# A change to a kernel

A Trainium2 kernel in raw Bass. Each change is traced through the code before it is run; then its result is given, and at the end why.

## The inputs

From the reference program:

~~~python
D_MODEL = 1024
BATCH = 1
SEQ = 1024
DEPTH = 2
N_MIXERS = 2
N_LRU_LAYERS = (DEPTH + N_MIXERS - 1) // N_MIXERS
N_RWKV_LAYERS = DEPTH // N_MIXERS
D_RNN = 1280
LRU_BLOCKS = 10
LRU_BLOCK = D_RNN // LRU_BLOCKS
CONV_WIDTH = 4
LRU_C = 8.0
LRU_MIN_RAD = 0.9
LRU_MAX_RAD = 0.999
RW_HEAD = 64
RW_HEADS = D_MODEL // RW_HEAD
LORA_DECAY = 64
LORA_AAA = 64
LORA_MV = 32
LORA_GATE = 160
N_SHIFT_MIX = 6
RW_GN_EPS = 64e-5
D_FF = ((8 * D_MODEL // 3 + 255) // 256) * 256
D_PLE = 256
RMS_EPS = 1e-6
_first_inputs = first_inputs
_narrow_inputs = first_inputs
DEPTH_2 = 1
CONV_WIDTH_2 = D_MODEL
CONV_SIZE = 31
SSM_WIDTH = D_MODEL // 2
SSM_GROUP = 16
SSM_GROUPS = SSM_WIDTH // SSM_GROUP
SSM_STATE = 64
DT_MIN = 0.001
DT_MAX = 0.1
LN_EPS = 1e-5
IN_SPLITS = (2 * CONV_WIDTH_2, CONV_WIDTH_2, SSM_WIDTH, SSM_WIDTH, D_MODEL, D_MODEL)
IN_WIDTH = sum(IN_SPLITS)
IN_OFFSETS = [int(v) for v in np.cumsum(IN_SPLITS)[:-1]]
_drawn_inputs = setup_inputs
def setup_inputs(seed=0):
    out = dict(first_inputs(seed))
    for name, value in second_inputs(seed + 1).items():
        if name != "x":
            out[name + "_2"] = value
    return out
def setup_inputs(seed=0):
    import zlib
    import numpy as np
    out = dict(_drawn_inputs(seed))
    spreads = {}
    factors = {'conv_b_2': 5.302,
     'conv_ln_gain_2': 3.648,
     'conv_ln_bias_2': 8.0,
     'ssm_lambda_re_2': 64.0,
     'ssm_lambda_im_2': 40.872,
     'ssm_log_dt_2': 44.208,
     'ssm_b_re_2': 57.296,
     'ssm_b_im_2': 58.672,
     'ssm_c_re_2': 58.928,
     'ssm_c_im_2': 56.64,
     'b_ssm_glu_2': 61.1,
     'post_norm_gain_2': 3.592}
    for name, (base, spread) in spreads.items():
        noise = np.random.default_rng([zlib.crc32(name.encode()), seed]).standard_normal(out[name].shape)
        drawn = base * np.exp(spread * noise) if base else spread * noise
        out[name] = jnp.asarray(drawn.astype(out[name].dtype))
    for name, factor in factors.items():
        out[name] = (out[name] * factor).astype(out[name].dtype)
    return out
~~~

## The kernel

This version passes the check below. Parts that the changes do not touch are left out, as marked.

~~~python
import numpy as np
import concourse.bass as bass
from concourse import mybir
from contextlib import ExitStack
P = 128
T = 1024
HALF = 512
D = 1024
DT = D // P
RNN = 1280
RT = RNN // P
FF = 2816
# ... lines 13 to 20 left out
CHUNK = 64
HEAD = 64
# ... lines 23 to 58 left out
def build(nc, A, out, stop=None, start=None):
# ... lines 60 to 63 left out
    with ctx:
# ... lines 65 to 112 left out
        H = sb("H", [P, DT, T])
# ... lines 114 to 125 left out
        def after(name, n):
            s = sig(name)
            return s.sem, s.at(n)
        def tick(name, by=1):
            return sig(name).sem, by
# ... lines 131 to 144 left out
        class Flow:
# ... lines 146 to 166 left out
            def extra(self, bank=None):
                if bank is None:
                    bank = self.next_bank
# ... lines 170 to 192 left out
            def hi(self, act, upto):
                while self.next_hi <= min(upto, len(self.strips) - 1):
                    n = self.next_hi
                    act.wait_ge(*after(*self.came[n]))
                    if n in self.scaled:
                        act.wait_ge(*after("w_scaled", self.scaled.index(n) + 1))
                    if n >= 3:
                        act.wait_ge(*after("w_mm", n - 2))
                    act.activation(self.slot(whi, n), self.raw[n], ACT.Copy).then_inc(*tick("w_hi"))
# ... lines 202 to 212 left out
            def half(self, turn, h):
                return ps[self.bank_of[turn]][:, h, :]
# ... lines 215 to 218 left out
            def out(self, turn):
                return tick(f"ps_out_{self.bank_of[turn]}")
# ... lines 221 to 311 left out
        class Fast:
# ... lines 313 to 400 left out
            def bank(self, q, j):
# ... lines 402 to 406 left out
        class FastOperand:
# ... lines 408 to 422 left out
            def part(self, act, i, j):
                m, h = {0: (j, 0), 1: (j + 4, 0), 4: (j + 4, 1)}[i]
                act.activation(self.lr[i][:, j, :], H[:, m, h * HALF:(h + 1) * HALF], ACT.Identity, scale=pcol(self.gain, m))\
                   .then_inc(*tick("n_raw"))
            def high(self, act, i, j):
                act.wait_ge(*{0: after("n_raw", j + 1), 1: after("n_raw", 2 * j + 5), 4: after("n_raw", 2 * j + 6),
                              2: after("n_t", j + 1), 3: after("n_t", 2 * j + 6)}[i])
                act.activation(self.hx[i][:, j, :], self.lr[i][:, j, :], ACT.Copy).then_inc(*tick("n_hi"))
            def high_whole(self, act, i):
                act.wait_ge(*after("n_t", 16 if i == 6 else 20))
                act.activation(self.hx[i][:, :, :], self.lr[i][:, :, :], ACT.Copy).then_inc(*tick("n_hi"))
# ... lines 434 to 499 left out
        class LateOperand(FastOperand):
            HI = {0: (1, 2), 2: (2, 2), 1: (9, 1)}
            WHOLE = {4: 13, 5: 14, 3: 15, 6: 16}
            def part(self, act, i, j):
                m, h = {0: (j, 0), 1: (j + 4, 0), 4: (j + 4, 1)}[i]
                act.activation(self.lr[i][:, j, :], H[:, m, h * HALF:(h + 1) * HALF], ACT.Identity, scale=pcol(self.gain, m))\
                   .then_inc(*tick("n_raw"))
            def high(self, act, i, j):
                act.wait_ge(*{0: after("n_raw", j + 1), 1: after("n_raw", j + 5), 2: after("n_t", j + 1)}[i])
                act.activation(self.hx[i][:, j, :], self.lr[i][:, j, :], ACT.Copy).then_inc(*tick("n_hi"))
            def high_whole(self, act, i):
                act.wait_ge(*(after("n_raw", 12) if i == 4 else after("n_t", {5: 8, 3: 12, 6: 16}[i])))
                act.activation(self.hx[i][:, :, :], self.lr[i][:, :, :], ACT.Copy).then_inc(*tick("n_hi"))
# ... lines 513 to 547 left out
        class FastFeed:
            FIRST = (0, 2, 1, 3, 4, 5, 6)
            def __init__(self, W, l, fast, X, Z, lr, room):
                self.W, self.l, self.fast, self.X, self.Z, self.lr = W, l, fast, X, Z, lr
                self.p, self.ph, self.pl_, self.gate, self.up, self.g = room
                w_in, w_out = A[f"ffn_in{l}"], A[f"ffn_out{l}"]
# ... lines 554 to 584 left out
            def emit(self, block, tail, ahead=3):
                W, X, Z, fast, lr = self.W, self.X, self.Z, self.fast, self.lr
# ... lines 587 to 589 left out
                e, s, hx, lx, units = fast.e, fast.s, fast.hx, fast.lx, fast.units
# ... lines 591 to 594 left out
                def part(t, v, i):
                    return t[i][:, 0:FAST_GROUPS[v - 1][1], :]
# ... lines 597 to 605 left out
                def _(sp):
                    def load_x(v, i):
# ... lines 608 to 613 left out
                        sp.dma_start(part(lr, v, i), HX[v - 1, i, :, 0:FAST_GROUPS[v - 1][1], :]).then_inc(*tick(f"x7_in_{i}", 16))
# ... lines 615 to 651 left out
                def _(act):
# ... lines 653 to 664 left out
                    def high(v, i):
                        act.wait_ge(*after(f"x7_in_{i}", 16 * v))
                        act.activation(part(hx, v, i), part(lr, v, i), ACT.Copy).then_inc(*tick("x7_hi"))
# ... lines 668 to 724 left out
                    act.activation(ph, p, ACT.Copy).then_inc(*tick("p_hi"))
# ... lines 726 to 742 left out
                def _(dve):
                    def wide(h):
                        return X.rms[:, h * HALF:(h + 1) * HALF].unsqueeze(1).to_broadcast([P, 2, HALF])
                    def gates(q, h):
# ... lines 747 to 753 left out
                        dve.tensor_tensor(g[:, :, h, :], fast.bank(q, 1 if h == 0 else 2), e[:, :, :], ALU.add).then_inc(*W.out(t))
# ... lines 755 to 769 left out
                    def hidden(q):
                        t = fast.turns[q][0]
                        dve.wait_ge(*after("w_mm", units[q][6] + 1))
                        dve.tensor_tensor(e[:, :, :], fast.bank(q, 0), wide(0), ALU.mult).then_inc(*W.out(t))
# ... lines 774 to 785 left out
                    def add_first(q, h):
                        t, o = fast.turns[q][1 if h == 0 else 2], rows(q, 0, h)
                        dve.wait_ge(*after("w_mm", units[q][1 if h == 0 else 4] + 1))
                        dve.tensor_tensor(o, fast.bank(q, 1 if h == 0 else 2), o, ALU.add).then_inc(*W.out(t))
# ... lines 790 to 799 left out
                    def add_last(q):
                        t, o = fast.turns[q][0], rows(q, 1, 0)
                        dve.wait_ge(*after("w_mm", units[q][6] + 1))
                        dve.tensor_tensor(o, fast.bank(q, 0), o, ALU.add).then_inc(*W.out(t))
# ... lines 804 to 859 left out
                    for m in range(DT):
# ... lines 861 to 863 left out
                        Z.scaled(dve, t, at_gate[m]).then_inc(*W.out(W.turn_of[at_gate[m]]))
# ... lines 865 to 923 left out
        class SsmPrepare:
# ... lines 925 to 977 left out
            def step(self, act):
                act.wait_ge(*after("sp_in", 48))
                act.activation(self.v["dt"][:, :], self.lam[:, 2, :], ACT.Exp).then_inc(*tick("sp_dt"))
# ... lines 981 to 986 left out
            def states_out_of(self, act, c):
# ... lines 988 to 991 left out
                act.activation(self.two[:, :, :].rearrange("p z n -> p (z n)"), W.flat(turn), ACT.Copy).then_inc(*W.out(turn))
# ... lines 993 to 1010 left out
            def on_vector(self, dve):
# ... lines 1012 to 1014 left out
                V = {n: t[:, :] for n, t in v.items()}
# ... lines 1016 to 1029 left out
                def angles():
# ... lines 1031 to 1044 left out
                    dve.tensor_scalar(V["th"], V["th"], PI, -PI, ALU.min, ALU.max).then_inc(*tick("sp_angle"))
# ... lines 1046 to 1190 left out
        class TimeMixIn:
# ... lines 1192 to 1246 left out
            def part(self, pe, n, turn, tiles, xs, signal):
                self.W.enter(pe, turn)
                for i, (j, (h_, l_)) in enumerate(zip(tiles, xs)):
                    for wp, xp in ((whi, h_), (whi, l_), (wlo, h_)):
                        for h in range(2):
                            mm = pe.matmul(self.W.half(turn, h), wp[n % 3][:, j, :], xp[:, h * HALF:(h + 1) * HALF],
                                           start=(i == 0 and wp is whi and xp is h_), stop=(i == len(xs) - 1 and wp is wlo))
                mm.then_inc(*tick(signal))
            def emit(self, block, last_read):
# ... lines 1256 to 1289 left out
                def _(sp):
# ... lines 1291 to 1316 left out
                    def store_first_pair(m):
                        for i, (name, j) in enumerate((("ks", 0), ("aa", 2), ("rr", 1), ("ab", 3))):
                            sp.wait_ge(*after("op_q", 4 * m + i + 1))
                            src = r_tile(m) if name == "rr" else L[name](m % 2)
                            sp.dma_start(scan.ops[:, m, j, :], src[:, 0:2 * CHUNK]).then_inc(*tick("scan_in_b", 16))
# ... lines 1322 to 1414 left out
                def _(act):
                    def x_high(z, k, src):
                        act.wait_ge(*x_free(z, k))
                        act.activation(xh[:, k, :], src, ACT.Copy).then_inc(*tick("tm_hi"))
# ... lines 1419 to 1435 left out
                    def moved(j):
# ... lines 1437 to 1440 left out
                        act.activation(qt[:, LEAD1:LEAD1 + T], W.flat(W.turn_of[n]), ACT.Copy).then_inc(*W.out(W.turn_of[n]))
                        W.hi(act, n + 3)
                    def hidden(j):
                        p = pre[j % 2]
                        act.wait_ge(*W.freed(W.turn_of[at_lora[2 * j + 1]]))
                        if j == 0:
                            act.activation(p[0:HEAD, :], p[0:HEAD, :], ACT.Tanh).then_inc(*tick("lora_act"))
# ... lines 1448 to 1450 left out
                        act.activation(hid[j][0], p, ACT.Copy).then_inc(*tick("lora_hi"))
                    def put(key, turn, dst):
# ... lines 1453 to 1455 left out
                        act.wait_ge(*after("w_mm", at[key] + 1))
                        act.activation(stage[j % 3], W.flat(turn), ACT.Copy).then_inc(*W.out(turn))
                        act.wait_ge(*W.freed(turn))
                        act.dma_start(dst, in_pairs(stage[j % 3])).then_inc(*tick(f"tm_out_{j % 3}", 16))
                    def put_gate(j):
# ... lines 1461 to 1464 left out
                        act.activation(gates_kept[j], W.flat(turn), ACT.Copy).then_inc(*W.out(turn))
                    def key_out(m):
# ... lines 1467 to 1474 left out
                        act.activation(L["ks"](z), W.flat(turn), ACT.Copy).then_inc(*W.out(turn))
# ... lines 1476 to 1492 left out
                    def powers(m):
# ... lines 1494 to 1497 left out
                        act.activation(pex[:, z, :, 1:1 + CHUNK], by_chunk(L["ss"](z)), ACT.Exp, scale=-DECAY).then_inc(*tick("op_p"))
                        act.wait_ge(*after("op_p", m + 1))
                        act.activation(L["ss"](z), L["ss"](z), ACT.Exp, scale=DECAY).then_inc(*tick("op_pi"))
                        act.activation(pc[:, m, :], pex[:, z, :, CHUNK], ACT.Copy).then_inc(*tick("op_pc"))
# ... lines 1502 to 1568 left out
                def _(dve):
# ... lines 1570 to 1630 left out
                    def finish(m):
# ... lines 1632 to 1645 left out
                        dve.tensor_tensor(by_chunk(rr), by_chunk(rr), pex[:, z, :, 1:1 + CHUNK], ALU.mult).then_inc(*tick("op_q"))
# ... lines 1647 to 1682 left out
                    dve.memset(reset[:, 0:T:CHUNK], 0.0).then_inc(*tick("op_consts"))
# ... lines 1684 to 1712 left out
        def first_layer():
            PART = (5, 5)
            with ExitStack() as c:
# ... lines 1716 to 1762 left out
                X = Operand(W, 0, "norm_mix0", xh, xl, rms[:, 0, :], rms[:, 1, :])
                Y = FastOperand(W, "norm_ffn0", fh, fl, fr, ftmp[:, :], rms[:, 0, :], rms[:, 1, :])
                Z = Operand(W, 1, "norm_ple0", zh, zl, rms[:, 0, :], up[:, :], gate[:, :], rms[:, 1, :])
# ... lines 1766 to 1794 left out
                with nc.Block() as block:
# ... lines 1796 to 1818 left out
                    def _(pe):
# ... lines 1820 to 1828 left out
                        def part(j, count):
                            pe.wait_ge(*after("y_lo", count - 1))
                            W.all_but_last(pe, at_out[j][:2], parts[j])
                            pe.wait_ge(*after("y_lo", count))
                            W.last(pe, at_out[j][:2], parts[j])
                            for n in at_out[j][2:]:
                                W.whole(pe, n, parts[j])
# ... lines 1836 to 1857 left out
                        part(1, RT)
                    @block.scalar
                    def _(act):
# ... lines 1861 to 1873 left out
                        def y_high(n):
# ... lines 1875 to 1877 left out
                            act.activation(ys[n][0], raw_y[n], ACT.Copy).then_inc(*tick("y_hi"))
# ... lines 1879 to 1914 left out
                        for m, s in enumerate(at_out[1]):
                            W.hi(act, s + 3)
                            act.wait_ge(*W.freed(W.turn_of[s]))
                            if m < 4:
                                Y.part(act, 0, m)
# ... lines 1920 to 1922 left out
                            else:
                                j = m - 4
                                Y.part(act, 1, j)
                                Y.part(act, 4, j)
# ... lines 1927 to 2085 left out
                F.passed()
                fast.passed()
                Y.passed()
                M.passed()
                prepare.passed()
                tail.passed()
                W.passed()
                operands_passed(2)
        @stage
        def rwkv_scan(QD, pc, o, room):
# ... lines 2096 to 2108 stand in the diff
            def half(e):
                return slice(e * HEAD, (e + 1) * HEAD)
            def by_m(t):
                return t.unsqueeze(1).to_broadcast([P, DT, CHUNK])
            def part(t, l, b):
# ... lines 2114 to 2119 stand in the diff
                c, l = n - STEPS[j][0], STEPS[j][1]
                return (c, l) if chunk(c) else None
            def before(n, j):
                return step(n, j - 1) if j > 0 else step(n - 1, 4)
            PERIODS = range(NC + 3)
            order, turned_order = {}, {}
            for n in PERIODS:
                for j in range(5):
                    if step(n, j) is not None:
# ... lines 2129 to 2138 stand in the diff
                incs.append(by)
            def claim_score(n):
                for h in range(2):
                    for e in range(2):
                        claim(("score", n, h, e))
            def claim_time(p, name):
# ... lines 2145 to 2168 stand in the diff
                t = turn[key]
                if t >= RING:
                    pe.wait_ge(*after(f"ring_{t % RING}", used(t)))
            def out(key):
                return tick(f"ring_{turn[key] % RING}")
            def gone(key):
                t = turn[key]
                return after(f"ring_{t % RING}", used(t) + incs[t])
            with nc.Block() as block:
                @block.sync
                def _(sp):
# ... lines 2180 to 2195 left out
                    for p in range(PAIRS):
                        if p + 1 < PAIRS:
                            load(p + 1, AT, 2, "ops_in_ar", after("pe_score", 4 * p + 4))
                            load(p + 1, BT, 2, "ops_in_bk", after("pe_time", 3 * p + 2))
                            load(p + 1, VT, 1, "ops_in_v", after("pe_time", 3 * p + 3))
# ... lines 2201 to 2204 left out
                def _(pe):
                    def score(n):
                        x = ops[:, :, :, (n % 2) * CHUNK:(n % 2 + 1) * CHUNK]
                        for h in range(2):
# ... lines 2209 to 2217 left out
                            for m in range(4 * h, 4 * h + 4):
                                for z, src in enumerate((BT, KT)):
                                    for e in range(2):
                                        r = half(1 - e if z == 0 else e)
                                        mm = pe.matmul(four[place(("score", n, h, e))][r, m - 4 * h, :].rearrange("p (j t) -> p j t", j=2),
# ... lines 2223 to 2225 left out
                    def in_time(p, name):
                        pe.wait_ge(*after("sc_const", 64))
                        if p >= 1:
                            pe.wait_ge(*after("ops_in_v" if name == "V" else "ops_in_bk", 16 * p))
                        for e in range(2):
                            enter(pe, ("time", p, name, e))
                        for m in range(DT):
                            for e in range(2):
                                mm = pe.transpose(eight[place(("time", p, name, e))][:, m, :],
                                                  ops[half(e), m, TURNED[name], :], seye[half(e), :])
                        mm.then_inc(*tick("pe_time"))
                    def inverse(w, x):
                        if x is not None:
                            cx, lx = x
                            ix = order[x]
                            pe.wait_ge(*after("sc_W", ix + 1))
                            if ix >= 2:
                                pe.wait_ge(*after("sc_XX", ix - 1))
                        if w is not None:
                            cw, lw = w
                            iw = order[w]
                            if lw == 0:
                                pe.wait_ge(*after("sc_turned", 2 * cw + 2))
                            else:
                                pe.wait_ge(*after("sc_XT", 2 * turned_order[cw, lw - 1] + 2))
                            pe.wait_ge(*after("sc_NT", iw + 1))
# ... lines 2252 to 2264 stand in the diff
                    def zed(n):
                        a = n % 2
                        pe.wait_ge(*gone(("score", n, 1, 1)))
                        pe.wait_ge(*gone(("time", n // 2, "V", 1)))
                        pe.wait_ge(*after("at_in", 16 * (n // 2 + 1)))
                        pe.wait_ge(*after("sc_S", n + 1))
                        enter(pe, ("Z", n))
                        for m in range(DT):
                            for e in range(2):
                                pe.matmul(eight[place(("Z", n))][half(e), m, :], G[half(e), n % 4, e, m, 0:CHUNK], UV[half(e), n % 4, e, m, :],
                                          start=True, stop=False)
                            for e in range(2):
                                mm = pe.matmul(eight[place(("Z", n))][half(e), m, :], at[half(e), m, a * CHUNK:(a + 1) * CHUNK], S[half(e), a, m, :],
                                               start=False, stop=True)
                        mm.then_inc(*tick("pe_Z"))
                    def u_step(n):
                        pe.wait_ge(*after("sc_XX", order[n, LEVELS - 1] + 1))
                        pe.wait_ge(*gone(("Z", n)))
                        enter(pe, ("U", n))
                        for m in range(DT):
                            for e in range(2):
                                mm = pe.matmul(eight[place(("U", n))][half(1 - e), m, :], XX[half(e), n % 4, 0, m, :], Z[half(e), n % 2, m, :],
                                               start=True, stop=True)
# ... lines 2288 to 2294 stand in the diff
                                mm = pe.matmul(eight[place(("S", n))][half(e), m, :], BK[:, n % 4, e, m, :], UV[:, n % 4, e, m, :],
                                               start=True, stop=True)
                        mm.then_inc(*tick("pe_S"))
                    def out_of_state(n):
                        a = n % 2
                        enter(pe, ("y", n))
                        pe.wait_ge(*after("rt_in", 16 * (n // 2 + 1)))
                        pe.wait_ge(*after("sc_S", n + 1))
                        for m in range(DT):
                            for e in range(2):
                                mm = pe.matmul(eight[place(("y", n))][half(e), m, :], S[half(e), a, m, :], rt[half(e), m, a * CHUNK:(a + 1) * CHUNK],
                                               start=(m == 0), stop=False, skip_group_check=True)
                        mm.then_inc(*tick("pe_ys"))
                    def out_of_scores(n):
                        pe.wait_ge(*gone(("U", n)))
                        for m in range(DT):
                            for e in range(2):
                                mm = pe.matmul(eight[place(("y", n))][half(e), m, :], UV[:, n % 4, e, m, :],
# ... lines 2313 to 2318 stand in the diff
                            if n - 3 < NC - 1:
                                state(n - 3)
                            out_of_scores(n - 3)
                        inverse(step(n, 1), before(n, 1))
# ... lines 2323 to 2344 stand in the diff
                        if w is None:
                            return
                        c, l = w
                        i = order[w]
# ... lines 2349 to 2376 stand in the diff
                            act.wait_ge(*after("op_out_ab_0", 0))
                        act.activation(Z[:, n % 2, :, :], eight[place(("Z", n))], ACT.Copy).then_inc(*out(("Z", n)))
                    def u_out(n):
                        act.wait_ge(*after("pe_U", n + 1))
                        act.activation(UV[half(1), n % 4, 0, :, :], eight[place(("U", n))][half(1), :, :], ACT.Copy)\
                           .then_inc(*out(("U", n)))
# ... lines 2383 to 2409 stand in the diff
                        pl.wait_ge(*after(("op_out_ks_0", "op_out_ks_0", "op_out_ks_1", "op_out_ab_1", "op_out_ab_1")[l], 0))
                        pl.memset(Wt[l][:, :, :], 0.0).then_inc(*tick("sc_zero"))
                    def begin(n):
                        x = XX[:, n % 4, 0, :, :]
                        pl.wait_ge(*after("sc_raw", 4 * n + 2))
                        pl.tensor_tensor(x, x, by_m(sfirst[:, :]), ALU.mult).then_inc(*tick("sc_first"))
                        pl.wait_ge(*after("sc_first", n + 1))
                        pl.tensor_tensor(x, x, by_m(seye[:, :]), ALU.add).then_inc(*tick("sc_eye_added"))
                    def level(w):
# ... lines 2419 to 2422 left out
                        pl.wait_ge(*after("sc_raw", 4 * n + 4))
                        if i >= NTS:
                            pl.wait_ge(*after("pe_W", i - NTS + 1))
                        pl.tensor_tensor(NT[:, i % NTS, :, :], Gx[n % 4], by_m(slevel[:, l, :]), ALU.mult)\
# ... lines 2427 to 2431 left out
                    for n in PERIODS:
                        for j in range(5):
                            level(step(n, j))
# ... lines 2435 to 2437 left out
                        if chunk(n + 1):
                            begin(n + 1)
                @block.vector
                def _(dve):
                    def score_out(n):
# ... lines 2443 to 2445 left out
                        for h in range(2):
                            dve.wait_ge(*after("pe_score", 2 * n + h + 1))
                            if n >= 4 and h == 0:
                                dve.wait_ge(*after("pe_y", n - 3))
                            for e in range(2):
                                dve.tensor_tensor(G[:, n % 4, e, 4 * h:4 * h + 4, :], four[place(("score", n, h, e))],
                                                  smask[:, :, :].rearrange("p a t -> p (a t)").unsqueeze(1).to_broadcast([P, 4, P]),
                                                  ALU.mult).then_inc(*out(("score", n, h, e)))
                    def turn_over(n, name):
                        for e in range(2):
                            dve.transpose(XX[half(1 - e), n % 4, 1, :, :].rearrange("p m t -> p (m t)"),
                                          XX[half(e), n % 4, 0, :, :].rearrange("p m t -> p (m t)")).then_inc(*tick(name))
                    def turned(n):
                        dve.wait_ge(*after("sc_eye_added", n + 1))
                        turn_over(n, "sc_turned")
                    def x_out(x):
                        if x is None:
                            return
                        n, l = x
                        k = order[x]
                        dve.wait_ge(*after("pe_XX", k + 1))
# ... lines 2467 to 2473 stand in the diff
                    def u_out(n):
                        dve.wait_ge(*after("pe_U", n + 1))
                        dve.tensor_copy(UV[half(0), n % 4, 1, :, :], eight[place(("U", n))][half(0), :, :]).then_inc(*out(("U", n)))
                    def state_out(n):
                        a = n % 2
                        dve.wait_ge(*after("pe_S", n + 1))
                        dve.wait_ge(*after("sc_S", n + 1))
                        dve.tensor_tensor(grown[:, :, :], eight[place(("S", n))], S[:, a, :, :], ALU.add).then_inc(*out(("S", n)))
                        dve.wait_ge(*gone(("S", n)))
                        dve.tensor_tensor(S[:, 1 - a, :, :], grown[:, :, :], pc[:, :, n:n + 1].to_broadcast([P, DT, HEAD]), ALU.mult)\
# ... lines 2484 to 2488 left out
                    for n in PERIODS:
                        x_out(before(n, 0))
                        if chunk(n - 3) and n - 3 < NC - 1:
                            state_out(n - 3)
                        x_out(before(n, 1))
                        if chunk(n + 1):
# ... lines 2495 to 2497 left out
                        if chunk(n + 1):
                            turned(n + 1)
                        x_out(before(n, 4))
                        if chunk(n - 2):
                            u_out(n - 2)
            passed({"sc_const": 64, "scan_in_a": 16, "scan_in_b": 144})
            passed({"at_in": 16 * PAIRS, "rt_in": 16 * PAIRS, "pe_score": 2 * NC, "pe_time": 3 * PAIRS, "sc_raw": 4 * NC, "sc_turned": 2 * NC,
                    "sc_XT": 2 * len(turned_order), "sc_zero": LEVELS})
            passed({n: 16 * (PAIRS - 1) for n in ("ops_in_ar", "ops_in_bk", "ops_in_v")})
            passed({f"ring_{b}": sum(incs[b::RING]) for b in range(RING)})
            passed({n: len(order) for n in ("pe_W", "pe_XX", "sc_W", "sc_NT", "sc_XX")})
            passed({n: NC for n in ("sc_first", "sc_eye_added", "pe_Z", "pe_U", "pe_ys", "pe_y", "sc_S")})
            passed({"pe_S": NC - 1})
        class TimeMixOut:
# ... lines 2512 to 2519 left out
            def emit(self, block, Y, fast):
# ... lines 2521 to 2579 left out
                def _(act):
# ... lines 2581 to 2585 left out
                    def roots(q):
                        for k in (2 * q, 2 * q + 1):
# ... lines 2588 to 2590 left out
                            act.activation(self.rs[k % 4], W.flat(self.vars[k]), ACT.Ln, scale=1.0 / HEAD, bias=eps[:, 1:2])\
# ... lines 2592 to 2595 left out
                    def high(k):
                        act.wait_ge(*after("ro_gated", k + 1))
                        act.activation(self.hi[:, k, :], o[:, k, :], ACT.Copy).then_inc(*tick("ro_hi"))
# ... lines 2599 to 2619 left out
                    for m, n in enumerate(at):
                        W.hi(act, n + 3)
                        act.wait_ge(*W.freed(W.turn_of[n]))
                        if m < 4:
                            Y.part(act, 0, m)
# ... lines 2625 to 2627 left out
                        else:
                            Y.part(act, 1, m - 4)
# ... lines 2630 to 2641 left out
                def _(dve):
                    def centre(k):
                        dve.wait_ge(*after("ro_sum", k + 1))
                        dve.scalar_tensor_tensor(out=o[:, k, :], in0=W.flat(self.sums[k]), scalar=-1.0 / HEAD, in1=o[:, k, :],
# ... lines 2646 to 2687 left out
        class Tail:
# ... lines 2689 to 2703 left out
            def scalar(self, act, m):
# ... lines 2705 to 2709 left out
                for z in range(2):
                    dst = self.sums[z] if m == 0 else self.squares[z]
                    if z == 0:
                        act.activation(dst, H[:, m, :], ACT.Square, scale=self.weight[:, m:m + 1]).then_inc(*tick("tail_sq"))
                    else:
                        act.activation(dst, H[:, m, :], ACT.Square).then_inc(*tick("tail_sq"))
# ... lines 2716 to 2738 left out
        ZC, GC, GS, XD = (dram(f"hyd_{n}", [DT, P, T]) for n in ("zc", "gc", "gs", "x"))
        U_, ZS = (dram(f"hyd_{n}", [SU, P, T]) for n in ("u", "zs"))
        class HybridIn:
            LEAD = TAPS - 1
            AT_ONCE = 7
            def __init__(self, W, xh, xl, tail, room):
# ... lines 2745 to 2756 left out
                self.number = {key: n for key, n in zip(self.order, self.at)}
                self.stored = [key for key in self.order if key[0] not in ("ca", "cb")]
            def emit(self, block, last_read):
# ... lines 2760 to 2765 left out
                dst = {"zc": ZC, "u": U_, "zs": ZS, "gc": GC, "gs": GS}
                func = {"zc": ACT.Silu, "u": ACT.Copy, "zs": ACT.Silu, "gc": ACT.Sigmoid, "gs": ACT.Sigmoid}
# ... lines 2768 to 2786 left out
                def _(act):
                    tail.scalar_root(act, 0)
                    act.wait_ge(*after("w_mm", last_read + 1))
                    for m in range(DT):
                        act.wait_ge(*after("x12", m + 1))
                        act.activation(xh[:, m, :], tmp[m % 2], ACT.Copy).then_inc(*tick("x12_hi"))
                    tail.scalar_root(act, 1)
                    for key, n in zip(order, at):
# ... lines 2795 to 2801 left out
                        elif kind != "ca":
# ... lines 2803 to 2807 left out
                            act.dma_start(dst[kind][i, :, :], stage[:, j % 4, :]).then_inc(*tick(f"hy_out_{j % 4}", 16))
# ... lines 2809 to 2812 left out
                def _(dve):
                    def taps():
                        n = 0
                        for k in range(DT):
                            c, even = cu[:, k % 2, :], H[:, k, :]
# ... lines 2818 to 2835 left out
                            dve.tensor_tensor(even, even, odd, ALU.add).then_inc(*tick("taps"))
# ... lines 2837 to 2895 left out
        def second_layer():
            with ExitStack() as c:
# ... lines 2898 to 2925 left out
                X = LateOperand(W, "norm_ffn1", fh, fl, fr, None, rms[:, 0, :], rms[:, 1, :])
                Z = Operand(W, 0, "norm_ple1", zh, zl, rms[:, 0, :], up[:, :], gate[:, :], rms[:, 1, :])
# ... lines 2928 to 2933 left out
                B = HybridIn(W, zh, zl, tail, ((gate[:, :], up[:, :]), st, cu, odd[:, :], sg[:, :], gain[:, :]))
# ... lines 2935 to 2948 left out
        def hybrid():
            with ExitStack() as c:
# ... lines 2951 to 2974 left out
                with nc.Block() as block:
# ... lines 2976 to 3045 left out
                    def _(act):
# ... lines 3047 to 3052 left out
                        def y_high(m):
                            act.wait_ge(*after("glu_z", m + 1))
                            act.wait_ge(*after("w_mm", at_glu[-1] + 1))
                            act.activation(yh[:, m, :], y[:, m, :], ACT.Copy).then_inc(*tick("y_hi"))
                        def silu(k):
                            act.activation(H[:, k, :], H[:, k, :], ACT.Silu, bias=pcol("ln_b2", k)).then_inc(*tick("ln_act"))
                        def c_high(k):
                            act.wait_ge(*after("ln_y", k + 1))
                            act.activation(ch[:, k, :], H[:, k, :], ACT.Copy).then_inc(*tick("c_hi"))
                        W.hi(act, 1)
                        for m in range(SU):
                            act.activation(yh[:, m, :], y[:, m, :], ACT.Copy).then_inc(*tick("y_hi"))
# ... lines 3065 to 3082 left out
                        for m in range(DT):
                            W.hi(act, at_so[m] + 2)
                            act.wait_ge(*after("co_added", m + 1))
                            act.activation(mh[:, m, :], H[:, m, :], ACT.Copy).then_inc(*tick("m_hi"))
# ... lines 3087 to 3172 left out
        def ssm(U_, y, rs):
            HS = SC * SSM_H
            with ExitStack() as c:
# ... lines 3176 to 3190 left out
                with nc.Block() as block:
# ... lines 3192 to 3303 left out
                    def _(act):
                        def turned(k):
                            act.wait_ge(*after("pe_ut", k + 1))
                            act.activation(ut[:, 8 * k:8 * k + 8, :].rearrange("p g c -> p (g c)"), flat[1], ACT.Copy).then_inc(*tick("su_t"))
                        def states(k):
# ... lines 3309 to 3311 left out
                            act.activation(b[:, k % 2, :, :, :].rearrange("p z q c -> p (z q c)"), flat[2], ACT.Copy).then_inc(*tick("sb_b"))
# ... lines 3313 to 3444 left out
def scan_constants():
    i, t = np.meshgrid(np.arange(P) % CHUNK, np.arange(CHUNK), indexing="ij")
    def step(i, t, s):
        return (i // (2 * s) == t // (2 * s)) & (i % (2 * s) < s) & (t % (2 * s) >= s)
# ... lines 3449 to 3505 left out
~~~

## The check

Each version is built for the chip and then run in the instruction-level simulator with its race detector on. The run must end, and the outputs must be finite and agree with the reference within bounds. A version can fail by a data race, a semaphore race, a deadlock, NaN or inf, wrong values, a read of memory that it has not written, or a refusal by the build. The simulator fills memory that was never written with NaN and refuses most reads of bytes that still belong to an earlier tile.

## Change 1, to the kernel above

~~~diff
--- before.py
+++ after.py
@@ -2096,13 +2096,16 @@
             NC = T // CHUNK
             PAIRS = NC // 2
             LEVELS = 5
-            RING = 4
+            RING = 6
             NTS = 6
             smask, slevel, sfirst, seye, ops, rt, at = room.mask, room.level, room.first, room.eye, room.ops, room.rt, room.at
             G, BK, UV, XX, Gx, NT, Wt, Z, S, grown = room.G, room.BK, room.UV, room.XX, room.Gx, room.NT, room.Wt, room.Z, room.S, room.grown
             bank = [ps[b // 2][:, b % 2, :] for b in range(8)]
             eight = [b.rearrange("p (m t) -> p m t", m=DT) for b in bank]
             four = [b.rearrange("p (m t) -> p m t", m=4) for b in bank]
+            def halves(b):
+                return [b[:, h * 4 * HEAD:(h + 1) * 4 * HEAD].rearrange("p (m t) -> p m t", m=DT) for h in range(2)]
+            w_bank, x_bank = halves(bank[0]), halves(bank[1])
             AT, RTS, BT, KT, VT = range(5)
             TURNED = {"B": BT, "K": KT, "V": VT}
             STEPS = ((0, 0), (1, 2), (2, 4), (0, 1), (1, 3))
@@ -2114,6 +2117,10 @@
                 return t.rearrange("p m (g b c) -> p (m g) b c", b=2, c=2 << l)[:, :, b, :]
             def part_of_tile(t, l, b):
                 return t.rearrange("p (g b c) -> p g b c", b=2, c=2 << l)[:, :, b, :]
+            def runs(t, l):
+                return t.rearrange("p (g c) -> p g c", c=2 << l)
+            def all_runs(t, l):
+                return t.rearrange("p m (g c) -> p (m g) c", c=2 << l)
             def chunk(n):
                 return 0 <= n < NC
             def step(n, j):
@@ -2129,10 +2136,11 @@
                         order[step(n, j)] = len(order)
                         if STEPS[j][1] < LEVELS - 1:
                             turned_order[step(n, j)] = len(turned_order)
-            def turns_in(n, j):
-                if not chunk(n) or n % 2 == 1:
-                    return ()
-                return {2: ("B", "K"), 4: ("V",)}.get(j, ())
+            def turned_in(n, j):
+                if n % 2 == 0 and chunk(n):
+                    return {2: (n // 2, "B"), 4: (n // 2, "V")}.get(j)
+                if n % 2 == 1 and chunk(n + 1):
+                    return {4: (n // 2 + 1, "K")}.get(j)
             turn, incs = {}, []
             def claim(key, by=1):
                 turn[key] = len(incs)
@@ -2145,24 +2153,23 @@
                 for e in range(2):
                     claim(("time", p, name, e), 2)
             claim_score(0)
+            claim_time(0, "K")
             for n in PERIODS:
                 if chunk(n - 3) and n - 3 < NC - 1:
                     claim(("S", n - 3))
                 if chunk(n + 1):
                     claim_score(n + 1)
-                if n % 2 == 1 and chunk(n - 2):
+                if chunk(n - 2):
                     claim(("Z", n - 2))
-                for name in turns_in(n, 2):
-                    claim_time(n // 2, name)
-                if n % 2 == 0 and chunk(n - 2):
-                    claim(("Z", n - 2))
+                if turned_in(n, 2):
+                    claim_time(*turned_in(n, 2))
                 if chunk(n - 2):
                     claim(("U", n - 2), 2)
                     claim(("y", n - 2))
-                for name in turns_in(n, 4):
-                    claim_time(n // 2, name)
+                if turned_in(n, 4):
+                    claim_time(*turned_in(n, 4))
             def place(key):
-                return 4 + turn[key] % RING
+                return 2 + turn[key] % RING
             def used(t):
                 return sum(incs[t % RING:t:RING])
             def enter(pe, key):
@@ -2252,13 +2259,13 @@
                         for m in range(DT):
                             if w is not None:
                                 for e in range(2):
-                                    mw = pe.matmul(part_of_tile(eight[iw % 2][half(e), m, :], lw, 0), NT[half(1 - e), iw % NTS, m, :],
+                                    mw = pe.matmul(runs(w_bank[iw % 2][half(e), m, :], lw), NT[half(1 - e), iw % NTS, m, :],
                                                    part_of_tile(XX[half(1 - e), cw % 4, 1, m, :], lw, 0), start=True, stop=True)
                                 if m == DT - 1:
                                     mw.then_inc(*tick("pe_W"))
                             if x is not None:
                                 for e in range(2):
-                                    mx = pe.matmul(part_of_tile(eight[2 + ix % 2][half(e), m, :], lx, 1), Wt[lx][half(e), m, :],
+                                    mx = pe.matmul(runs(x_bank[ix % 2][half(e), m, :], lx), Wt[lx][half(e), m, :],
                                                    part_of_tile(XX[half(e), cx % 4, 0, m, :], lx, 1), start=True, stop=True)
                                 if m == DT - 1:
                                     mx.then_inc(*tick("pe_XX"))
@@ -2288,7 +2295,7 @@
                         mm.then_inc(*tick("pe_U"))
                     def state(n):
                         pe.wait_ge(*gone(("U", n)))
-                        pe.wait_ge(*gone(("time", n // 2, "K", 1)))
+                        pe.wait_ge(*gone(("time", n // 2, "B", 1)))
                         enter(pe, ("S", n))
                         for m in range(DT):
                             for e in range(2):
@@ -2313,6 +2320,7 @@
                                                G[:, n % 4, e, m, CHUNK:2 * CHUNK], start=False, stop=(m == DT - 1), skip_group_check=True)
                         mm.then_inc(*tick("pe_y"))
                     score(0)
+                    in_time(0, "K")
                     for n in PERIODS:
                         inverse(step(n, 0), before(n, 0))
                         if chunk(n - 3):
@@ -2323,22 +2331,18 @@
                         if chunk(n + 1):
                             score(n + 1)
                         inverse(step(n, 2), before(n, 2))
-                        if n % 2 == 1 and chunk(n - 2):
+                        if chunk(n - 2):
                             zed(n - 2)
-                        for name in turns_in(n, 2):
-                            in_time(n // 2, name)
+                        if turned_in(n, 2):
+                            in_time(*turned_in(n, 2))
                         inverse(step(n, 3), before(n, 3))
-                        if n % 2 == 0 and chunk(n - 2):
-                            zed(n - 2)
-                        if n % 2 == 1 and chunk(n - 2):
+                        if chunk(n - 2):
                             out_of_state(n - 2)
                         inverse(step(n, 4), before(n, 4))
-                        if n % 2 == 0 and chunk(n - 2):
-                            out_of_state(n - 2)
                         if chunk(n - 2):
                             u_step(n - 2)
-                        for name in turns_in(n, 4):
-                            in_time(n // 2, name)
+                        if turned_in(n, 4):
+                            in_time(*turned_in(n, 4))
                 @block.scalar
                 def _(act):
                     def w_out(w):
@@ -2349,28 +2353,27 @@
                         act.wait_ge(*after("pe_W", i + 1))
                         if c == 0:
                             act.wait_ge(*after("sc_zero", l + 1))
-                        act.activation(part(Wt[l][:, :, :], l, 0), part(eight[i % 2], l, 0), ACT.Copy).then_inc(*tick("sc_W"))
-                    def spread(n):
+                        act.activation(part(Wt[l][:, :, :], l, 0), all_runs(w_bank[i % 2], l), ACT.Copy).then_inc(*tick("sc_W"))
+                    def to_xx(n):
                         act.wait_ge(*gone(("score", n, 1, 1)))
+                        if n >= 4:
+                            act.wait_ge(*after("pe_U", n - 3))
+                        for e in range(2):
+                            act.activation(XX[half(e), n % 4, 0, :, :], G[half(1 - e), n % 4, e, :, 0:CHUNK], ACT.Copy).then_inc(*tick("sc_raw"))
+                    def to_gx(n):
                         if n == 2:
                             act.wait_ge(*after("op_out_aa_0", 0))
                         if n >= 4:
                             act.wait_ge(*after("sc_NT", order[n - 4, LEVELS - 1] + 1))
-                            act.wait_ge(*after("pe_U", n - 3))
-                        for e in range(2):
-                            act.activation(XX[half(e), n % 4, 0, :, :], G[half(1 - e), n % 4, e, :, 0:CHUNK], ACT.Copy).then_inc(*tick("sc_raw"))
                         for e in range(2):
                             act.activation(Gx[n % 4][half(1 - e), :, :], G[half(1 - e), n % 4, e, :, 0:CHUNK], ACT.Copy).then_inc(*tick("sc_raw"))
-                    def time_out(p, name):
+                    def time_out(p, name, e, a):
                         dst = UV if name == "V" else BK
-                        act.wait_ge(*after("pe_time", 3 * p + 1 + ("B", "K", "V").index(name)))
+                        act.wait_ge(*after("pe_time", 3 * p + 1 + ("K", "B", "V").index(name)))
                         if p >= 2:
-                            act.wait_ge(*after("pe_y", 2 * p - 2))
-                        for e in range(2):
-                            for a in range(2):
-                                act.activation(dst[half(1 - e if name == "B" else e), (2 * p + a) % 4, e, :, :],
-                                               eight[place(("time", p, name, e))][half(a), :, :], ACT.Copy)\
-                                   .then_inc(*out(("time", p, name, e)))
+                            act.wait_ge(*(after("pe_y", 2 * p - 2) if name == "V" else after("pe_S", 2 * p - 3 + a)))
+                        act.activation(dst[half(1 - e if name == "B" else e), (2 * p + a) % 4, e, :, :],
+                                       eight[place(("time", p, name, e))][half(a), :, :], ACT.Copy).then_inc(*out(("time", p, name, e)))
                     def z_out(n):
                         act.wait_ge(*after("pe_Z", n + 1))
                         if n == 0:
@@ -2383,27 +2386,43 @@
                     def y_out(n):
                         act.wait_ge(*after("pe_y", n + 1))
                         act.activation(o[:, :, n * CHUNK:(n + 1) * CHUNK], eight[place(("y", n))], ACT.Copy).then_inc(*out(("y", n)))
-                    spread(0)
+                    to_xx(0)
+                    to_gx(0)
+                    for e in range(2):
+                        time_out(0, "K", e, 0)
                     for n in PERIODS:
+                        p, even = n // 2, n % 2 == 0
                         w_out(step(n, 0))
+                        if turned_in(n - 1, 4):
+                            for e in range(2 if even else 1):
+                                for a in ((1,) if even else (0, 1)):
+                                    time_out(*turned_in(n - 1, 4), e, a)
                         if chunk(n - 3):
                             y_out(n - 3)
                         w_out(step(n, 1))
+                        if not even and turned_in(n - 1, 4):
+                            for a in range(2):
+                                time_out(*turned_in(n - 1, 4), 1, a)
+                        w_out(step(n, 2))
                         if chunk(n + 1):
-                            spread(n + 1)
-                        w_out(step(n, 2))
-                        if n % 2 == 1 and chunk(n - 2):
+                            to_xx(n + 1)
+                        if chunk(n - 2):
                             z_out(n - 2)
-                        for name in turns_in(n, 2):
-                            time_out(n // 2, name)
                         w_out(step(n, 3))
-                        if n % 2 == 0 and chunk(n - 2):
-                            z_out(n - 2)
+                        if chunk(n + 1):
+                            to_gx(n + 1)
+                        if turned_in(n, 2):
+                            for a in range(2):
+                                time_out(*turned_in(n, 2), 0, a)
                         w_out(step(n, 4))
+                        if turned_in(n, 2):
+                            for a in range(2):
+                                time_out(*turned_in(n, 2), 1, a)
                         if chunk(n - 2):
                             u_out(n - 2)
-                        for name in turns_in(n, 4):
-                            time_out(n // 2, name)
+                        if not even and turned_in(n, 4):
+                            for e in range(2):
+                                time_out(*turned_in(n, 4), e, 0)
                 @block.gpsimd
                 def _(pl):
                     def zero(l):
@@ -2467,7 +2486,7 @@
                         if l > 0:
                             dve.wait_ge(*after("sc_XX", order[n, l - 1] + 1))
                         mine = part(XX[:, n % 4, 0, :, :], l, 1)
-                        dve.tensor_tensor(mine, part(eight[2 + k % 2], l, 1), mine, ALU.add).then_inc(*tick("sc_XX"))
+                        dve.tensor_tensor(mine, all_runs(x_bank[k % 2], l), mine, ALU.add).then_inc(*tick("sc_XX"))
                         if l < LEVELS - 1:
                             dve.wait_ge(*after("sc_XX", k + 1))
                             turn_over(n, "sc_XT")
~~~

### Trace

1. The hunks in order.
- `RING` 4 to 6; new views `w_bank`, `x_bank`: the two 256-column halves of PSUM `bank[0]` and `bank[1]`, each [P, 8, 32].
- New helpers `runs`, `all_runs`.
- `turns_in` becomes `turned_in`: B at (even n, j=2), V at (even n, j=4), K of the next pair at (odd n, j=4).
- Claim order: K(0) after `claim_score(0)`, Z always before B; `place` gives banks 2 to 7.
- `inverse`: W products go to `w_bank[iw % 2]`, X products to `x_bank[ix % 2]`.
- `state` waits on B's turn in place of K's.
- PE order: `in_time(0, "K")` added; `zed`, `out_of_state` at fixed positions.
- ScalarE: `w_out` reads `w_bank`; `spread` splits into `to_xx`, `to_gx`; `time_out` becomes one copy, order ("K", "B", "V"), with a `pe_S` wait for BK.
- ScalarE loop reordered.
- `x_out` reads `x_bank[k % 2]`.

2. Shapes. A half is `4 * HEAD` = 256 fp32 = 1024 bytes, 32 columns per m. At l=0 `part_of_tile` gives [16, 2] and `runs` on 32 columns with `c=2` gives [16, 2]; at l=4, [1, 32] on both. `all_runs` gives 128 x 2 at l=0, as `part` does. Starts are 0 or 1024 bytes; writer TensorE, readers ScalarE and VectorE, all legal for PSUM. Every product has `start=True, stop=True`, so cleared written-bits cost nothing. Shapes agree.

3. Banks of W. Before, product iw went to `eight[iw % 2]`: bank 0 or bank 1. Now both `w_bank[0]` and `w_bank[1]` lie in bank 0. Writers: matmuls to `w_bank[iw % 2][half(e), m, :]`, e = 0, 1, so all four quadrants. Reader: `act.activation(..., all_runs(w_bank[i % 2], l), ACT.Copy).then_inc(*tick("sc_W"))`, all 128 partitions, behind `pe_W >= i + 1`. Is product i+1 held until the copy of product i has ended?

4. The `order` numbering. n=0: (0,0)=0 at j=0, (0,1)=1 at j=3. n=1: (1,0)=2, (0,2)=3, (1,1)=4, (0,3)=5 at j=0, 1, 3, 4. n=2: (2,0)=6, (1,2)=7, (0,4)=8, (2,1)=9, (1,3)=10. In `inverse(step(n, j), before(n, j))`, x is the step just before w, so ix = iw − 1 when both exist. The wait is `pe.wait_ge(*after("sc_W", ix + 1))`, that is `sc_W >= iw`: the copy of product iw−1 has completed. With x present, bank 0 is closed.

5. The case x is None. At n=1, j=0: w=(1,0), iw=2, x = step(0,4) = chunk −1, None. No `sc_W` wait stands here, but the earlier `inverse(step(0,4), before(0,4))` has w None, x=(0,1), ix=1, and waits `sc_W >= 2`; copy 1 is done. At n=0, j=3: x None, and j=1 had x=(0,0) with `sc_W >= 1`. At n=1, j=3: j=2 had x=(0,2), `sc_W >= 4`, and iw=4. At the end, n=16, j=1: iw follows (14,3), whose x turn at j=0 waited for its copy. Bank 0 is ordered on every trip.

6. Banks of X. Before, product ix went to bank 2 or 3. Now both halves lie in bank 1. Writer: matmuls to `x_bank[ix % 2][half(e), m, :]`, all quadrants. Reader: `dve.tensor_tensor(mine, all_runs(x_bank[k % 2], l), mine, ALU.add).then_inc(*tick("sc_XX"))` behind `pe_XX >= k + 1`. The only direct wait is unchanged: `if ix >= 2: pe.wait_ge(*after("sc_XX", ix - 1))`, which covers reads 0 to ix−2. Read ix−1 is in the other half of the same bank. Does another wait cover it?

7. Run it. n=1, j=0: w=2, x None. j=1: w=(0,2), iw=3, x=(1,0), ix=2: waits `sc_W >= 3`, `sc_XX >= 1`, `sc_XT >= 2 * turned_order[0,1] + 2` = 4, which follows read 1. Closed for ix=2. Then `score(2)`, then j=2: w None, x=(0,2), ix=3: waits only `sc_W >= 4` and `sc_XX >= 2`, reads 0 and 1. Read 2 (`x_out(before(1, 1))`, bytes 0 to 1023 of bank 1) is not covered. `sc_W >= 4` comes from ScalarE's `w_out` of product 3, behind `pe_W >= 4` only. The lines of `score` with its waits are left out; ring waits there name score, S, Z, U, time and y readers of earlier turns, issued before read 2 on VectorE.

8. A middle trip, n=2. j=1: w=(1,2), x=(2,0), ix=6: `sc_XX >= 5`; `sc_XT` for (1,1), which follows read 4; `sc_W >= 7` rests on `sc_turned` of chunk 2, which VectorE issues before `x_out(before(1, 4))` and read 5. Read 5 is `x_out(before(2, 0))`, released by `pe_XX >= 6` from the j=0 call. `state(n - 3)` does not yet run. So the matmuls of product 6 write `x_bank[0]` while VectorE may read `x_bank[1]`. The same gap returns wherever nothing else intervenes. The Trainium skill (PSUM — Partial Sum Buffer) states that two engines on the same bank and quadrant collide even at disjoint columns, and that guards go by bank, not by address. Finding: a TensorE write and a VectorE read of bank 1 with no order between them.

9. Ring. Claims: score(0) t0–3, K(0) t4–5, score(1) t6–9, B(0) t10–11, V(0) t12–13, score(2) t14–17, K(1) t18–19. PE enters in this order; later periods enter S, score, Z, B, y, U, time, with y entered before U as before. `enter` at t12 needs `ring_0 >= used(12)` = 2 from score(0) and score(1) copies; both come. Each time turn still gets two increments: K's a=0 at the end of the odd period, a=1 at the next even one; the last K, (7), is claimed at n=13 and finished at n=14.

10. `pe_time`. Order K(0), B(0), V(0), K(1): counts 3p+1, 3p+2, 3p+3 match the new index. The load wait `pe_time >= 3 * p + 2` still covers both B and K. K(p+1) waits `ops_in_bk >= 16(p+1)`, whose load rests on B(p) one period earlier; no cycle.

11. BK reuse. K(2), a=0 overwrites slot 0, read by `state(0)`; it waits `pe_S >= 1`, given at n=3, j=0, before the copy at the end of n=3. a=1 waits `pe_S >= 2`, given at n=4. `state` waits on B(e=1); K's a=1 copies precede it on ScalarE, whose queue is strict FIFO. `sc_raw` keeps the order 2 XX, 2 Gx per chunk, so 4n+2 and 4n+4 hold.

12. Weighing. Steps 9 to 11 show no deadlock and no missed count; bank 0 is closed by `sc_W >= ix + 1`. Bank 1 is shared by a writer and a reader of different halves while the wait stays at `sc_XX >= ix - 1`, first at ix=3 or ix=6, by n=2. The missing order holds on every schedule and comes before any value is compared. The forecast is a data race, a PSUM bank conflict; the doubt is whether the detector guards by bank or by byte.

Verdict before the run: it fails with a data race (chance of passing: 17 in 100).

### Result

The version failed with a data race.

~~~text
PsumBankConflict: PSUM bank conflict (core 0): PE WRITE(psA) and the earlier DVE READ(psA) both use PSUM bank 1, partitions 0-31, and nothing orders them: the earlier instruction is DVE instruction #994 and engine PE is only synchronized with DVE instructions through #993.
Prior Instruction I-19534 : DVE TensorTensor wait:S[signal39]>=44 out=[dt.float32@sc_XX_329_set+1026:[[4096, 128], [4, 128], [1, 2]]] in=[dt.float32@psA_set+512:[[1024, 128], [1, 256]], dt.float32@sc_XX_329_set+1026:[[4096, 128], [4, 128], [1, 2]]] op=AluOpType.add  update:S[signal35]++1
Current Instruction I-13107 :  PE Matmult wait:S[signal35]>=19 out=[dt.float32@psA_set+768:[[1024, 64], [1, 32]]] in=[dt.float32@sc_XX_329_set+8:[[4096, 64], [16, 4], [1, 8]], dt.float32@sc_Wt2_333_set:[[512, 64], [1, 64]]] start_tensor_calc=True stop_tensor_calc=True tile_size=(64, 64) tile_position=(0, 0) 
~~~

## Trying a fix

Step 7 found this: the DVE read at `psA_set+512` is product 2, (1,0), in `x_bank[0]`; the PE write at `psA_set+768` is product 3, (0,2), in `x_bank[1]`. PE must wait for read `ix - 1`. Bank 0 already has such a wait.

~~~diff
--- before.py
+++ after.py
@@ -2247,6 +2247,6 @@
                             ix = order[x]
                             pe.wait_ge(*after("sc_W", ix + 1))
-                            if ix >= 2:
-                                pe.wait_ge(*after("sc_XX", ix - 1))
+                            if ix >= 1:
+                                pe.wait_ge(*after("sc_XX", ix))
                         if w is not None:
                             cw, lw = w
~~~

`sc_XX >= ix` counts reads 0 to ix−1, so every earlier read of bank 1 ends before product ix. On VectorE, `x_out` of ix−1, score and chunk turns ahead of it included, rests on no work that PE issues after this wait, so no cycle appears. The X products lose their overlap with the preceding read, but both halves stay in one bank and `RING` stays 6. The remaining doubt is a second fault, such as reused memory behind left-out lines, reached by the earlier `to_xx` or BK copies. Chance of passing: 82 in 100.

The patched version passed the check.

The run confirms that `sc_XX >= ix` closes the conflict without a deadlock; the patched version was not run on a chip. The patch cures the fault, and between the X products and their reads it adds only the order that two halves of one bank need. Because the wait stands before the loop over `m`, it also holds the W matmuls of the same call, which write bank 0 and do not need it. It gives up the overlap of product ix with read ix−1. The forecast's claim about what `x_out` rests on guesses at the left-out lines that place `score_out`.

## Why change 1 failed

The deciding rule comes from the Trainium skill, "PSUM — Partial Sum Buffer": two engines on one bank and quadrant collide even at disjoint columns. Before the change, `eight[2 + ix % 2]` gave consecutive products banks 2 and 3, so a wait that covered reads 0 to ix−2 covered the last reader of the bank being written. By that page a chip would raise a collision error and mostly return wrong reads when the two overlap (not run).

The trace in hindsight. Steps 6 and 7 decided it. Two clauses of step 7 are false. The first is on ScalarE's copy: `sc_W >= 4` is not behind `pe_W >= 4` only, since product 3 is (0,2) and `if c == 0: act.wait_ge(*after("sc_zero", l + 1))` adds a wait on a GpSimd memset. The second is on the ring waits of `score`: turns 14 to 17 of `score(2)` share their slots only with earlier score, K and B turns, since no S, Z, U or y turn is claimed yet, and the K and B turns are read on ScalarE, not on VectorE. Neither the memset wait nor those copies order read 2, so the finding stands.

Step 7 rested on the left-out waits of `score`; the message shows that they do not order the pair. It also settles the doubt of step 12: the detector guards by bank and partitions, not by byte. The first pair reported is the one at ix=3, since an even ix such as 6 would write `x_bank[0]`.

The failing run stopped there. The patched version ran to the end with the ring, the `time_out` order and the BK waits of steps 9 to 11 unchanged, which bears out their finding of no deadlock, and with bank 0 ordered as step 5 says. The gap of step 8 is closed by the same wait.

To carry over. When two alternating PSUM buffers are packed into halves of one bank, recheck the writer's waits: together with any order that already holds, they must cover the most recent reader of that bank and quadrant on another engine, not only the reader two turns back.
